# A change to a kernel

A Trainium2 kernel in raw Bass. Each change is traced through the code before it is run; then its result is given, and at the end why.

## The inputs

From the reference program:

~~~python
D_MODEL = 1024
BATCH = 1
SEQ = 512
DEPTH = 2
DEC_BATCH = 1
DEC_SEQ = 32
PAST_LEN = 256
CHUNK = 64
HEAD_DIM = 64
H_A = 8
H_B = 4
H_C = 16
D_A = H_A * HEAD_DIM
D_B = H_B * 2 * HEAD_DIM
D_C = H_C * HEAD_DIM
IN_AB = 3 * D_A + 3 * D_B
IN_C = 3 * D_C + H_C
A_LEFT_CHUNKS = 8
A_PAST = A_LEFT_CHUNKS * CHUNK
A_BAND = A_PAST + CHUNK
REL_CLIP = 128
D_FF = 2816
N_SUB = 3
MACARON_W = 0.5
Q_BLOCK = 128
EPS = 1e-6
NEG_INF = -1e30
FORGET_BIAS_INIT = 3.0
ATTN_SCALE = HEAD_DIM ** -0.5
kernel_name = 'hybrid_chunk_stream_encoder_step'
_drawn_inputs = setup_inputs
def setup_inputs(seed: int = 0) -> dict:
    key = jax.random.key(seed)
    ks = jax.random.split(key, 32)
    n_even = (DEPTH + 1) // 2
    n_odd = DEPTH // 2
    a_win = min(A_PAST, PAST_LEN)
    def nrm(k, shape, s):
        return jax.random.normal(k, shape, jnp.float32) * s
    return {
        'x_prompt': nrm(ks[0], (BATCH, SEQ, D_MODEL), 1.0),
        'x_sample': nrm(ks[1], (DEC_BATCH, DEC_SEQ, D_MODEL), 1.0),
        'c_prompt': nrm(ks[2], (BATCH, D_MODEL), 1.0),
        'c_sample': nrm(ks[3], (DEC_BATCH, D_MODEL), 1.0),
        'cache_a_k': nrm(ks[4], (n_even, DEC_BATCH, a_win, H_A, HEAD_DIM), 1.0),
        'cache_a_v': nrm(ks[5], (n_even, DEC_BATCH, a_win, H_A, HEAD_DIM), 1.0),
        'cache_b_k': nrm(ks[6], (n_even, DEC_BATCH, PAST_LEN, H_B, 2 * HEAD_DIM), 1.0),
        'cache_b_v': nrm(ks[7], (n_even, DEC_BATCH, PAST_LEN, H_B, 2 * HEAD_DIM), 1.0),
        'cache_c_k': nrm(ks[8], (n_odd, DEC_BATCH, PAST_LEN, H_C, HEAD_DIM), 1.0),
        'cache_c_v': nrm(ks[9], (n_odd, DEC_BATCH, PAST_LEN, H_C, HEAD_DIM), 1.0),
        'cache_c_logf': jax.nn.log_sigmoid(FORGET_BIAS_INIT + nrm(ks[10], (n_odd, DEC_BATCH, PAST_LEN, H_C), 1.0)),
        'w_ada': nrm(ks[11], (DEPTH, D_MODEL, 3 * N_SUB * D_MODEL), 0.1 * D_MODEL ** -0.5),
        'b_ada': nrm(ks[12], (DEPTH, 3 * N_SUB * D_MODEL), 0.02),
        'norm_pre': 1.0 + nrm(ks[13], (DEPTH, N_SUB, D_MODEL), 0.05),
        'norm_post': 1.0 + nrm(ks[14], (DEPTH, N_SUB, D_MODEL), 0.05),
        'ffn_w_gate': nrm(ks[15], (DEPTH, 2, D_MODEL, D_FF), D_MODEL ** -0.5),
        'ffn_w_up': nrm(ks[16], (DEPTH, 2, D_MODEL, D_FF), D_MODEL ** -0.5),
        'ffn_w_down': nrm(ks[17], (DEPTH, 2, D_FF, D_MODEL), D_FF ** -0.5),
        'w_in_ab': nrm(ks[18], (n_even, D_MODEL, IN_AB), D_MODEL ** -0.5),
        'w_out_ab': nrm(ks[19], (n_even, D_A + D_B, D_MODEL), (D_A + D_B) ** -0.5),
        'relpos_a': nrm(ks[20], (n_even, H_A, 2 * REL_CLIP + 1), 0.2),
        'lambda_b': nrm(ks[21], (n_even, 4, HEAD_DIM), 0.1),
        'subln_b': 1.0 + nrm(ks[22], (n_even, 2 * HEAD_DIM), 0.05),
        'w_in_c': nrm(ks[23], (n_odd, D_MODEL, IN_C), D_MODEL ** -0.5),
        'b_f': FORGET_BIAS_INIT + nrm(ks[24], (n_odd, H_C), 0.5),
        'w_out_c': nrm(ks[25], (n_odd, D_C, D_MODEL), D_C ** -0.5),
    }
def setup_inputs(seed=0):
    import zlib
    import numpy as np
    out = dict(_drawn_inputs(seed))
    spreads = {}
    factors = {'relpos_a': 2.927}
    for name, (base, spread) in spreads.items():
        noise = np.random.default_rng([zlib.crc32(name.encode()), seed]).standard_normal(out[name].shape)
        drawn = base * np.exp(spread * noise) if base else spread * noise
        out[name] = __import__('jax').numpy.asarray(drawn.astype(out[name].dtype))
    for name, factor in factors.items():
        out[name] = (out[name] * factor).astype(out[name].dtype)
    return out
~~~

## The kernel

This version passes the check below. Parts that the changes do not touch are left out, as marked.

~~~python
from contextlib import ExitStack
import numpy as np
import concourse.bass as bass
from concourse import mybir
F32 = mybir.dt.float32
F32R = mybir.dt.float32r
I32 = mybir.dt.int32
ALU = mybir.AluOpType
ACT = mybir.ActivationFunctionType
AX = mybir.AxisListType
P = 128
DM = 1024
KT = DM // P
SEQ, DEC, PAST = 512, 32, 256
TOK = SEQ + DEC
# ... lines 16 to 18 left out
FT = D_FF // P
DK = FT // 2
# ... lines 21 to 26 left out
PSLOTS = 4
# ... lines 28 to 30 left out
NRAW, NHL = 4, 2
KIND = ["ffn", "ab", "ffn", "ffn", "c", "ffn"]
JOB = 512
JOB_U = 4
JOBS = 2 * 9 * DM // JOB
# ... lines 36 to 44 stand in the diff
LIN_STEPS = 12
class Stream:
    def __init__(self):
        self.units = []
        self.used = [0] * NRAW
# ... lines 50 to 52 left out
    def add(self, name, n, split=True, ring=NRAW):
        self.first[name] = len(self.units)
        for k in range(n):
            slot = k % ring if ring != NRAW else (self.start + k) % NRAW
            prev = self.last[slot]
            self.used[slot] += 1
# ... lines 59 to 64 left out
def plan():
    s = Stream()
    s.add("ada_start", JOB_U * FIRST_JOBS, split=False)
    for j, kind in enumerate(KIND):
        if kind == "ffn":
            for seg, job in enumerate((True, False)):
                for t in range(GU_TRIPS[j][seg]):
                    for name in TRIP[job]:
                        s.add(f"gu{j}_{seg}_{t}_{name}", 1, split=not name.startswith("ada"))
            s.add(f"out{j}", 2 * KT)
        else:
            if kind == "c":
                s.add("forget", 1)
            s.add(f"qkv{j}", 3 * KT, ring=3)
            s.add(f"out{j}", KT)
        if j + 1 < NSUB:
            s.add(f"gap{j}", JOB_U * GAP_JOBS, split=False)
    return s
def unit_at(s, run, k, i=None, step=0, count=1):
    n = (s.first[run] if isinstance(run, str) else run) + k
    def prev_split(m):
        idx = s.units[m][2]
# ... lines 87 to 98 stand in the diff
    di = us[1][2] - us[0][2] if count > 1 and idx is not None else 0
# ... lines 100 to 109 stand in the diff
    return unit_at(s, first, 0, i, len(trip), GU_TRIPS[j][seg] - 1)
def program(nc, ins, outs):
    (x_prompt, x_sample, c_prompt, c_sample, ca_k, ca_v, cb_k, cb_v, cc_k, cc_v, cc_logf,
     w_ada, b_ada, norm_pre, norm_post, ffn_wg, ffn_wu, ffn_wd, w_in_ab, w_out_ab, relpos,
     lambda_b, subln_b, w_in_c, b_f, w_out_c) = ins
    (y_p, y_s, pa_k, pa_v, pb_k, pb_v, pc_k, pc_v, pc_lf, sa_k, sa_v, sb_k, sb_v, sc_k, sc_v, sc_lf) = outs
    ws = plan()
    def colblocks(w):
        return w.rearrange("(k p) (f n) -> f p k n", p=P, n=P)
    ada_d = [w_ada[l].rearrange("(u k p) (c n) -> c u p k n", p=P, n=JOB, k=2) for l in range(2)]
    mod_dram = nc.dram_tensor("mod_rows", (2, JOBS * JOB), F32, kind="Internal").ap()
# ... lines 121 to 142 left out
    with ExitStack() as ctx:
        def sem(name):
            return ctx.enter_context(nc.semaphore(name))
        cursor = [((nc.sbuf_base + 63) // 64) * 64]
        def sb_at(name, shape, dt, offset):
            return nc.alloc_sbuf_tensor_at(name, shape, dt, offset=offset)
        def size(shape):
            return int(np.prod(shape[1:])) * 4
        def sb(name, shape, dt=F32):
            t = sb_at(name, shape, dt, cursor[0])
            cursor[0] += (size(shape) + 31) // 32 * 32
            return t
        raw = sb("raw", [P, NRAW, DK, P])
        w_hi = sb("w_hi", [P, NHL, DK, P], F32R)
        w_lo = sb("w_lo", [P, NHL, DK, P], F32R)
        x = sb("x", [P, KT, TOK])
        h_at = cursor[0]
        h_hi = sb("h_hi", [P, KT, TOK], F32R)
        h_lo = sb("h_lo", [P, KT, TOK], F32R)
# ... lines 162 to 170 stand in the diff
        warm = sb("warm", [P, NSUB])
        silu_c = sb("silu_c", [P, KT, 2])
        mod_out = sb("mod_out", [2, JOB])
        mod_in = sb("mod_in", [48, P])
# ... lines 175 to 188 left out
        act_hi = sb("act_hi", [P, FT, TOK], F32R)
# ... lines 190 to 200 left out
        cursor[0] = union
# ... lines 202 to 220 left out
        cursor[0] = mixer_top
# ... lines 222 to 224 left out
        clf_nat = sb("clf_nat", [P, 2, 16])
        bf_col = sb("bf_col", [16, 1])
        logf = sb("logf", [16, TOK])
        decay = sb("decay", [16, SEQ + PAST + DEC])
# ... lines 229 to 233 left out
        ones16 = sb_at("ones16", [16, TOK], F32, mixer_top + 4 * 2176)
        lin = ctx.enter_context(nc.psum_tensor("lin", [P, 4, 512], F32))
        ps_s = ctx.enter_context(nc.psum_tensor("ps_s", [P, 2, 512], F32))
        ps_t = ctx.enter_context(nc.psum_tensor("ps_t", [P, 512], F32))
# ... lines 238 to 250 left out
        raw_in = [sem(f"raw_in{k}") for k in range(NRAW)]
        unit_done = sem("unit_done")
        hi_done = sem("hi_done")
        hi_half = sem("hi_half")
        lo_done = sem("lo_done")
# ... lines 256 to 264 left out
        prod_done = sem("prod_done")
        act_hi_done = sem("act_hi_done")
# ... lines 267 to 276 left out
        t_done = sem("t_done")
        t_done_p = sem("t_done_p")
        h_done_p = sem("h_done_p")
        h_done = sem("h_done")
# ... lines 281 to 286 stand in the diff
        mod_turned = sem("mod_turned")
        coef = sem("coef")
        kv_evac = sem("kv_evac")
        tr_ps = sem("tr_ps")
# ... lines 291 to 318 left out
        fl_done = sem("fl_done")
# ... lines 320 to 359 left out
        class Stage:
# ... lines 361 to 374 left out
            def ev(self):
                return off[self.kind]["ev"] + 3 * self.st + 6 * self.ii
# ... lines 377 to 381 left out
            def unit(self, k):
                run = "qkv1" if self.kind == "ab" else "qkv4"
                if self.i is None:
                    return unit_at(ws, run, 3 * self.st + k)
                return unit_at(ws, run, 3 * self.st + k, self.i, 6, self.trips)
        def stages(eng, kind, emit, after_first=None):
            emit(Stage(kind, 0))
            if after_first is not None:
# ... lines 390 to 393 left out
            emit(Stage(kind, 7))
            emit(Stage(kind, 8))
        def settle(eng):
            eng.sem_inc(settled, 1)
# ... lines 398 to 407 stand in the diff
            found = []
            for s in range(STEPS + 2):
                if st.new is not None and s in (5, 9, 12):
                    found.append((s, "turn"))
                j = s - lag
                if st.att is not None and 0 <= j < 10 and (st.att != "b" or j % 2):
                    found.append((s, "probs"))
            return found
        def ffn_index(j):
            return KIND[:j].count("ffn")
        def segments(eng, j, emit):
            for seg, n in enumerate(GU_TRIPS[j]):
                if n:
                    t0 = GU_TRIPS[j][0] * seg
                    loop(eng, n - 1, lambda i, seg=seg, t0=t0: emit(seg, i, t0, False))
                    emit(seg, n - 1, t0, True)
        def after_up(w_split, j, seg, i, a, last):
# ... lines 425 to 431 stand in the diff
                w_split(unit_at(ws, f"out{j}", 0), DK)
        def first_of(j):
            return first_gu(j) if KIND[j] == "ffn" else unit_at(ws, "forget" if KIND[j] == "c" else f"qkv{j}", 0)
        def first_gu(j):
            seg = 0 if GU_TRIPS[j][0] else 1
            return unit_at(ws, f"gu{j}_{seg}_0_gate0", 0)
        def next_down(j, i, a):
            return unit_at(ws, f"out{j}", 2 * a + 2, i, 4, KT // 2 - 1)
        def by_vector(n):
            return n > QT and (n - QT) % 2 == 0
        def copies_to(n):
            return sum(by_vector(q) == by_vector(n) for q in range(n + 1))
        def keys(t):
# ... lines 445 to 461 stand in the diff
            sp.dma_start(c_rows[8:16, :], c_sample.rearrange("g (k p) -> (g k) p", p=P)).then_inc(const_in, 16)
            for k, src in enumerate((norm_pre, norm_post)):
                sp.dma_start(norm_rows[48 * k:48 * k + 48, :],
                             src.rearrange("l s (k p) -> (l s k) p", p=P)).then_inc(const_in, 16)
            for l in range(2):
                sp.dma_start(ada_rows[:, l, :], b_ada[l].rearrange("(f p) -> f p", p=P)).then_inc(const_in, 16)
            sp.dma_start(x_nat[:, 0:QT, :], x_prompt[0].rearrange("(t q) n -> q t n", q=P)).then_inc(x_in, 16)
            sp.dma_start(x_nat[0:DEC, QT, :], x_sample[0]).then_inc(x_in, 16)
            for n in range(FIRST_JOBS):
                for k in range(JOB_U):
                    load_ada(unit_at(ws, "ada_start", JOB_U * n + k), 0, n, k)
            for j, kind in enumerate(KIND):
                if kind == "ffn":
                    for seg, n in enumerate(GU_TRIPS[j]):
# ... lines 476 to 509 left out
                if j + 1 < NSUB:
                    for k in range(JOB_U * GAP_JOBS):
                        if j == 0 and k == JOB_U:
                            sp.wait_ge(rel_dram, 32)
                            sp.wait_ge(mean_done, 2)
                            for hd in range(8):
                                src = bass.AP(rel_scratch.tensor, 384 * P * hd + P - 1, [[384 - 1, P], [1, 2 * P]])
                                sp.dma_start(rel_bias[:, hd, :], src).then_inc(rel_loaded, 16)
                        layer, job = divmod(GAP_JOB0[j] + k // JOB_U, JOBS // 2)
                        load_ada(unit_at(ws, f"gap{j}", k), layer, job, k % JOB_U)
            for n in range(2 * (QT + 1)):
                a, t = divmod(n, QT + 1)
                c = slice(a * SEQ, a * SEQ + DM // 2)
                sp.wait_ge(nat_v if by_vector(n) else nat_a, copies_to(n))
                if t < QT:
                    sp.dma_start(y_p[0, t * P:(t + 1) * P, c], x_nat[:, t, c]).then_inc(stored, 16)
                else:
                    sp.dma_start(y_s[0, :, c], x_nat[0:DEC, t, c]).then_inc(stored, 16)
            sp.wait_ge(stored, 32 * (QT + 1))
            for par in range(2):
                sp.wait_ge(kv_stored[par], 64 * 8)
            sp.wait_ge(lf_stored, 32)
        @block.gpsimd
        def _(pool):
            nc.gpsimd.memset(ident[:], 0.0).then_inc(pool_const, 1)
# ... lines 535 to 548 left out
            def store_job(job):
                pool.wait_ge(job_copied, job + 1)
                settle(pool)
                pool.dma_start(mod_dram[:, bass.ds(job * JOB, JOB)], mod_out[:, :]).then_inc(job_stored, 16)
# ... lines 553 to 561 left out
            def post_norm(j):
                pool.wait_ge(rstd_done, 2 * j + 2)
                pool.wait_ge(y_copied, 1 + 8 * (j + 1))
                for m in POOL_Y:
                    nc.gpsimd.tensor_tensor(y[:, m, :], y[:, m, :], rstd[:], ALU.mult).then_inc(y_norm_p, 1)
            def pre_norm(j):
                pool.wait_ge(rstd_done, 2 * j + 1)
                pool.wait_ge(coef, coef_ready[j])
                for m in sorted(POOL_X + POOL_H):
                    if m in POOL_X:
                        pool.wait_ge(h_lo_done, 8 * j + m - 3)
                        nc.gpsimd.tensor_tensor(slot4(m), x[:, m, :], rstd[:], ALU.mult).then_inc(t_done_p, 1)
# ... lines 574 to 629 left out
            pool.dma_start(clf_nat[:], cc_logf[0, 0].rearrange("(t q) h -> q t h", q=P)).then_inc(fl_in, 16)
            pool.dma_start(bf_col[:], b_f.rearrange("a h -> h a")).then_inc(fl_in, 16)
            pool.wait_ge(fl_done, FL_DECAY)
            pool.dma_start(dec_scratch[:, :], decay[:]).then_inc(fl_dram, 16)
# ... lines 634 to 642 left out
        def _(pe):
            def products(u, out, k, moving_hi, moving_lo, first, last):
                hl = u["hl"]
# ... lines 646 to 652 left out
            def unit(u, out, tiles, hi, lo, k0=0, first=True, last=True, gradual=None):
                pe.wait_ge(lo_done, u["idx"] + 1)
                for k in range(tiles):
                    if gradual is not None:
# ... lines 657 to 659 left out
                m.then_inc(unit_done, 1)
            def ada_unit(u, k, job, out=ps_t[0:2, :]):
                if k == 0 and job >= FIRST_JOBS:
                    pe.wait_ge(job_copied, job)
                pe.wait_ge(raw_in[u["slot"]], u["landed"])
                w = raw[:, u["slot"], 0:KT, :].rearrange("p (k a) n -> p k (a n)", k=2)
                for t in range(2):
# ... lines 667 to 672 stand in the diff
                    q = 2 * (JOB // P * n + b)
                    m = nc.tensor.transpose(ps_o[:, q:q + 2], mod_out[:, b * P:(b + 1) * P], ident[0:2, 0:2])
                m.then_inc(mod_turned if n == FIRST_JOBS - 1 else first_turned, 1)
            def turn_mod(j):
                pe.wait_ge(mod_loaded, 32 * (j + 1))
                n = 48 if j + 1 < NSUB else 16
                nc.tensor.transpose(ps_o[:, 0:n], mod_in[0:n, :], ident[0:n, 0:n]).then_inc(mod_turned, 1)
            def mean(src, first, last):
                for a in range(2):
                    m = nc.tensor.matmul(ps_s[:, a, 0:HALF], mean_w[:], src[:, a * HALF:(a + 1) * HALF],
# ... lines 683 to 704 left out
            nc.tensor.transpose(ps_s[:, 0, 16:112], norm_rows[:], ident[0:96, 0:96]).then_inc(const_tr, 1)
            nc.tensor.transpose(ps_s[:, 1, 0:72], ada_rows[:, 0, :], ident[0:72, 0:72])
            nc.tensor.transpose(ps_s[:, 1, 72:144], ada_rows[:, 1, :], ident[0:72, 0:72]).then_inc(const_tr, 1)
            pe.wait_ge(x_in, 32)
            for m in range(KT):
# ... lines 710 to 713 left out
                nc.tensor.transpose(lin[:, 2 * (m % 2) + 1, 0:DEC], x_nat[0:DEC, QT, m * P:(m + 1) * P],
                                    ident[0:DEC, 0:DEC]).then_inc(xt_ps, 1)
# ... lines 716 to 725 left out
            def stage(st):
# ... lines 727 to 730 left out
                def lin_chunk(s, half):
# ... lines 732 to 734 left out
                    if part == 0 and half == 0:
                        pe.wait_ge(lo_done, u["idx"] + 1)
                        if k == 2 or st.st > 0:
                            pe.wait_ge(kv_evac, evs + (0, -1, 1)[k])
                        elif k == 1 and st.kind == "c":
                            pe.wait_ge(fl_done, 1)
                    kt = 2 * part + half
                    if st.st == 0 and k == 0 and st.i is None and (st.kind == "ab"):
                        pe.wait_ge(h_lo_done, 8 + kt + 1)
                    m = products(u, out, kt, h_hi[:, kt, :], h_lo[:, kt, :], kt == 0, kt == KT - 1)
                    if kt == KT - 1:
# ... lines 746 to 755 stand in the diff
                    elif step == 9:
                        pe.wait_ge(kv_evac, evs + 2)
                        src = vT[:, :]
                    n = tr_plan(st).index((step, "turn"))
                    wait_tr(base + n)
                    if step in (5, 9):
                        for t in range(QT):
                            m = nc.tensor.transpose(ps_t[:, t * P:(t + 1) * P], src[:, t * P:(t + 1) * P], ident[:])
                    else:
                        pe.wait_ge(cache_k[new], 16 * (st.same_new + 1))
                        nc.tensor.transpose(ps_t[0:DEC, 0:P], kT[:, new, SEQ:TOK], ident[:])
                        nc.tensor.transpose(ps_t[0:DEC, P:2 * P], vT[:, SEQ:TOK], ident[:])
                        for c in range(2):
                            m = nc.tensor.transpose(ps_t[:, (2 + c) * P:(3 + c) * P], ck_nat[:, new, c, :], ident[:])
# ... lines 770 to 793 left out
                def transpose_probs(j, q):
                    t = order[j][0]
                    slot = (j - 1 if att == "b" else j) % PSLOTS
# ... lines 797 to 836 left out
                def turn_out(q):
# ... lines 838 to 841 left out
                    nc.tensor.transpose(ps_o[:, (2 + q % 2) * P:(2 + q % 2) * P + r], o_nat[0:r, q % 2, :],
                                        ident[0:r, 0:r]).then_inc(ot_ps, 1)
# ... lines 844 to 862 left out
            for j, kind in enumerate(KIND):
                if kind == "ffn":
                    def gu(seg, i, t0, j=j, first=False):
                        base = FT * ffn_index(j)
                        for name in TRIP[seg == 0]:
# ... lines 868 to 874 stand in the diff
                            pe.wait_ge(prod_done if up else gate_read, base + f)
                            unit(u, int(up), KT, h_hi, h_lo, gradual=8 * j if first and name == "gate0" else None)
                    n_job, n_plain = GU_TRIPS[j]
                    gu(0 if n_job else 1, 0, 0, first=True)
# ... lines 879 to 888 left out
                    def down(i, j=j):
                        for k in range(4):
                            m = 2 * i + k // 2
                            if k % 2 == 0:
                                pe.wait_ge(y_copied, 1 + 8 * j + m - 1)
                            unit(unit_at(ws, f"out{j}", k, i, 4, KT // 2), k // 2, DK, act_hi, act_lo,
                                 k0=DK * (k % 2), first=k % 2 == 0, last=k % 2 == 1)
                    loop(pe, KT // 2, down)
# ... lines 897 to 906 stand in the diff
                        for t in range(QT + 1):
                            m = nc.tensor.transpose(ps_s[0:rows(t), 0, 16 * t:16 * t + 16],
                                                    logf[:, t * P:t * P + rows(t)], ident[0:16, 0:16])
                        m.then_inc(fl_ps, 1)
                        for t in range(QT + 1):
                            t0 = t * P if t < QT else SEQ + PAST
                            m = nc.tensor.transpose(ps_s[0:rows(t), 1, 16 * t:16 * t + 16],
                                                    decay[:, t0:t0 + rows(t)], ident[0:16, 0:16])
# ... lines 915 to 917 left out
                    if kind == "ab":
                        for hd in range(4):
# ... lines 920 to 925 left out
                            nc.tensor.transpose(ps_s[:, 1, 0:DEC], b_nat[0:DEC, hd, QT, :],
                                                ident[0:DEC, 0:DEC]).then_inc(ot_ps, 1)
# ... lines 928 to 949 left out
        def _(act):
            def w_split(u, tiles):
                act.wait_ge(raw_in[u["slot"]], u["landed"])
                act.wait_ge(unit_done, u["hl_free"])
                nc.scalar.activation(w_hi[:, u["hl"], 0:tiles, :], raw[:, u["slot"], 0:tiles, :], ACT.Copy)\
                    .then_inc(hi_done, 1)
            def half_split(u, half, halves):
                if half == 0:
                    act.wait_ge(raw_in[u["slot"]], u["landed"])
                    act.wait_ge(unit_done, u["hl_free"])
# ... lines 960 to 962 left out
            def std(n):
# ... lines 964 to 966 left out
                nc.scalar.activation(two(rstd[:]), ps_s[:, :, 0:HALF], ACT.Sqrt, bias=eps[:, 0:1]).then_inc(std_done, 1)
# ... lines 968 to 978 left out
            def hidden(j):
                own = KT - len(POOL_H)
                act.wait_ge(coef, coef_ready[j])
                for m in range(KT):
# ... lines 983 to 995 left out
                    nc.scalar.activation(h_hi[:, m, :], h, ACT.Copy).then_inc(h_hi_done, 1)
            def square_out(j, m, a, u):
                act.wait_ge(unit_done, u["n"] + 1)
                act.wait_ge(sq_added, 8 * j + 1 + m - 1)
                nc.scalar.activation(two(work[:, a, :]), pair(a), ACT.Square).then_inc(sq_done, 1)
            def copy_job(u, job):
                act.wait_ge(unit_done, u["n"] + 1)
                if isinstance(job, int) and job < FIRST_JOBS:
                    act.wait_ge(first_turned, job)
                else:
                    act.wait_ge(job_stored, 16 * (job - FIRST_JOBS))
                    act.wait_ge(mod_turned, 1)
                src = start_bank(job) if isinstance(job, int) and job < FIRST_JOBS else ps_t[0:2, :]
                nc.scalar.activation(mod_out[:, :], src, ACT.Copy).then_inc(job_copied, 1)
# ... lines 1010 to 1012 left out
            nc.scalar.activation(silu_c[:].rearrange("p k g -> p g k"),
                                 ps_s[:, 0, 0:16].rearrange("p (g k) -> p g k", g=2), ACT.Silu).then_inc(silu_c_done, 1)
# ... lines 1015 to 1023 left out
            def stage(st):
# ... lines 1025 to 1027 left out
                def evac(k):
                    u = st.unit(k)
                    act.wait_ge(unit_done, u["n"] + 1)
# ... lines 1031 to 1033 left out
                def empty_turn(step):
                    n = plan_t.index((step, "turn"))
                    act.wait_ge(tr_ps, st.at("tr") + n + 1)
                    if step in (5, 9):
# ... lines 1038 to 1040 left out
                        nc.scalar.activation(dst, ps_t[:, :], ACT.Copy).then_inc(tr_out, 1)
                    else:
                        nc.scalar.activation(k_nat[0:DEC, st.new, QT, :], ps_t[0:DEC, 0:P], ACT.Copy)
                        nc.scalar.activation(v_nat[0:DEC, st.new, QT, :], ps_t[0:DEC, P:2 * P], ACT.Copy)
                        nc.scalar.activation(ckT[:, st.new, :], ps_t[:, 2 * P:4 * P], ACT.Copy).then_inc(tr_out, 1)
                def empty_probs(j, q, lag):
# ... lines 1047 to 1050 left out
                    if t < QT:
                        nc.scalar.activation(probsT[:, q % 2, 0:t + 1, :].rearrange("p b n -> p (b n)"),
                                             ps_t[:, 0:(t + 1) * P], ACT.Copy).then_inc(tr_out, 1)
# ... lines 1054 to 1065 left out
                def out_hi(q):
# ... lines 1067 to 1069 left out
                    nc.scalar.activation(o_hi[:, st.tile_of(-1), t * P:t * P + r],
                                         ps_o[:, (2 + q % 2) * P:(2 + q % 2) * P + r], ACT.Copy).then_inc(o_hi_done, 1)
# ... lines 1072 to 1100 left out
            for j, kind in enumerate(KIND):
                if kind == "ffn":
                    base = FT * ffn_index(j)
# ... lines 1104 to 1108 left out
                    def gu(seg, i, t0, last, j=j, base=base):
                        for a in range(2):
                            f = 2 * (i + t0) + a
                            w_split(gu_unit(ws, j, seg, f"up{a}", i), KT)
# ... lines 1113 to 1122 stand in the diff
                    def down(i, last=False, j=j):
                        for a in range(2):
                            w_split(unit_at(ws, f"out{j}", 2 * a + 1, i, 4, KT // 2 - 1), DK)
                            if not (last and a == 1):
                                w_split(next_down(j, i, a), DK)
                            square_out(j, 2 * i + a, a, unit_at(ws, f"out{j}", 2 * a + 1, i, 4, KT // 2 - 1))
                    with act.Fori(0, KT // 2 - 1) as i:
                        down(i)
                    warm_sqrt(j)
                    down(KT // 2 - 1, last=True)
# ... lines 1133 to 1138 stand in the diff
                        nc.scalar.activation(l_t[:], u_t[:], ACT.Ln).then_inc(fl_act, 1)
                    def empty_forget():
                        for n, (dst, k) in enumerate(((lf_nat, 0), (dqT, 1))):
                            act.wait_ge(fl_ps, 2 + n)
                            nc.scalar.activation(dst[:, 0:QT, :], ps_s[:, k, 0:64].rearrange("p (t h) -> p t h", h=16),
                                                 ACT.Copy).then_inc(fl_act, 1)
                            nc.scalar.activation(dst[0:DEC, QT, :], ps_s[0:DEC, k, 64:80], ACT.Copy).then_inc(fl_act, 1)
                    stages(act, kind, stage, empty_forget if kind == "c" else None)
                    if kind == "ab":
# ... lines 1148 to 1151 left out
                        for hd in range(4):
                            act.wait_ge(ot_ps, 20 + 2 * hd + 1)
                            nc.scalar.activation(o_hi[:, 4 + hd, 0:SEQ], ps_s[:, 0, :], ACT.Copy).then_inc(o_hi_done, 1)
# ... lines 1155 to 1177 left out
        def _(dve):
            def w_split(u, tiles):
                dve.wait_ge(hi_done, u["idx"] + 1)
                nc.vector.tensor_tensor(w_lo[:, u["hl"], 0:tiles, :], raw[:, u["slot"], 0:tiles, :],
                                        w_hi[:, u["hl"], 0:tiles, :].bitcast(F32), ALU.subtract).then_inc(lo_done, 1)
            def half_split(u, half, halves):
                dve.wait_ge(*((hi_done, u["idx"] + 1) if half else (hi_half, halves + 1)))
                t = slice(4 * half, 4 * half + 4)
                i = nc.vector.tensor_tensor(w_lo[:, u["hl"], t, :], raw[:, u["slot"], t, :],
                                            w_hi[:, u["hl"], t, :].bitcast(F32), ALU.subtract)
                if half:
                    i.then_inc(lo_done, 1)
            coef_n = [0]
            def step(ins):
# ... lines 1192 to 1197 stand in the diff
            def gain(a, j):
                return norms[:, a, j, :].rearrange("p (k o) -> p k o", o=1).broadcast_to([P, KT, 2])
            def coef_in(j):
                dve.wait_ge(mod_turned, j + 1)
                dve.wait_ge(h_hi_done, 8 * j)
                src = mod_ps[:, 8:24, :] if j > 0 else mod_ps0
                step(nc.vector.tensor_tensor(co_tmp[:], src, bias(j, 0, 16), ALU.add))
                step(nc.vector.tensor_copy(co_shift[:], co_tmp[:, 0:KT, :]))
                step(nc.vector.scalar_tensor_tensor(co_scale[:], co_tmp[:, KT:2 * KT, :], 1.0, gain(0, j), ALU.add, ALU.mult))
                assert coef_n[0] == coef_ready[j], (j, coef_n[0], coef_ready[j])
# ... lines 1208 to 1219 left out
            def pre_norm(j):
                if j > 0:
                    inverse(2 * j + 1)
                for m in range(KT + 1):
                    if m == 1 and j > 0:
                        w_split(first_of(j), KT)
                    if m < KT and m not in POOL_X:
                        if m >= 4:
                            dve.wait_ge(h_lo_done, 8 * j + m - 3)
                        nc.vector.tensor_tensor(slot4(m), x[:, m, :], rstd[:], ALU.mult).then_inc(t_done, 1)
# ... lines 1230 to 1233 left out
            def post_norm(j):
# ... lines 1235 to 1237 left out
                for m in range(KT + 1):
                    if m < KT and m not in POOL_Y:
                        nc.vector.tensor_tensor(y[:, m, :], y[:, m, :], rstd[:], ALU.mult).then_inc(y_norm, 1)
# ... lines 1241 to 1249 left out
            def take_out(j, m, a, last):
                dve.wait_ge(sq_done, sq_base[j] + m + 1)
                nc.vector.tensor_copy(two(y[:, m, :]), pair(a)).then_inc(y_copied, 1)
                if not last:
                    dve.wait_ge(sq_added, 8 * j + 1 + m)
                    nc.vector.tensor_tensor(sq_sum[:], sq_sum[:], work[:, a, :], ALU.add).then_inc(sq_added, 1)
            dve.wait_ge(silu_c_done, 1)
            nc.vector.tensor_copy(norms[:].rearrange("p a s k -> p (a s k)"), ps_s[:, 0, 16:112]).then_inc(vec_const, 1)
            dve.wait_ge(const_tr, 2)
            nc.vector.tensor_copy(ada_b[:].rearrange("p l f -> p (l f)"), ps_s[:, 1, 0:144]).then_inc(vec_const, 1)
            dve.wait_ge(vec_const, 2)
            for m in range(KT):
                dve.wait_ge(xt_ps, m + 1)
# ... lines 1263 to 1268 stand in the diff
            nc.vector.tensor_reduce(lam[:, 0:2], lam_p, AX.X, ALU.add).then_inc(lam_done, 1)
            inverse(1)
            dve.wait_ge(lam_done, 3)
            step(nc.vector.tensor_tensor(lam[:, 4:5], lam[:, 3:4], lam[:, 2:3], ALU.subtract))
            step(nc.vector.tensor_scalar(lam[:, 7:8], lam[:, 4:5], -LAM_INIT, None, ALU.add))
            step(nc.vector.tensor_scalar(sub_g[:], sub_g[:], 1.0 - LAM_INIT, None, ALU.mult))
# ... lines 1275 to 1279 left out
            w_split(first_of(0), KT)
            pre_norm(0)
            def stage(st):
# ... lines 1283 to 1326 left out
                def combine(q):
# ... lines 1328 to 1331 left out
                    nc.vector.tensor_scalar(probs[0:r, b, 0:n], probs[0:r, b, 0:n], row_inv[0:r, 2 * q + 1:2 * q + 2],
                                            lam[0:r, 7:8], ALU.mult, ALU.mult).then_inc(comb_half, 1)
                    dve.wait_ge(comb_half, st.at("comb") + q + 1)
                    nc.vector.scalar_tensor_tensor(probs[0:r, a, 0:n], probs[0:r, a, 0:n], row_inv[0:r, 2 * q:2 * q + 1],
                                                   probs[0:r, b, 0:n], ALU.mult, ALU.add).then_inc(comb_done, 1)
                def take(j, q):
# ... lines 1338 to 1348 left out
                    nc.vector.tensor_scalar(o_nat[0:r, nq % 2, HD * hh:HD * hh + HD],
                                            ps_o[0:r, (q % 2) * P:(q % 2) * P + HD], row_inv[0:r, j:j + 1],
                                            None, ALU.mult).then_inc(o_read, 1)
# ... lines 1352 to 1377 left out
            def forget_gate():
                count = [0]
                def fl(ins, wait=True):
                    count[0] += 1
                    ins.then_inc(fl_done, 1)
                    if wait:
                        dve.wait_ge(fl_done, count[0])
                dve.wait_ge(fl_in, 32)
                dve.wait_ge(unit_done, unit_at(ws, "forget", 0)["n"] + 1)
                fl(nc.vector.tensor_scalar(two(z_t[:]), pair(1)[0:16], bf_col[:, 0:1], None, ALU.add))
                fl(nc.vector.scalar_tensor_tensor(e_t[:], z_t[:], -1.0, z_t[:], ALU.mult, ALU.min))
                dve.wait_ge(fl_act, 1)
                fl(nc.vector.tensor_scalar(u_t[:], e_t[:], 1.0, None, ALU.add))
                fl(nc.vector.scalar_tensor_tensor(logf[:], u_t[:], -1.0, e_t[:], ALU.add, ALU.subtract))
                dve.wait_ge(fl_act, 2)
                fl(nc.vector.reciprocal(u_t[:], u_t[:]))
                fl(nc.vector.tensor_tensor(logf[:], logf[:], u_t[:], ALU.mult))
                fl(nc.vector.tensor_tensor(l_t[:], l_t[:], logf[:], ALU.subtract))
                fl(nc.vector.scalar_tensor_tensor(logf[:], z_t[:], 0.0, l_t[:], ALU.min, ALU.subtract))
                fl(nc.vector.memset(ones16[:], 1.0))
                fl(nc.vector.tensor_tensor_scan(decay[:, 0:SEQ], ones16[:, 0:SEQ], logf[:, 0:SEQ], 0.0,
                                                ALU.mult, ALU.add), False)
# ... lines 1400 to 1406 stand in the diff
                                           ALU.subtract))
                assert count[0] == FL_DECAY
            def coefs_after(j):
                if j + 1 < NSUB:
                    coef_in(j + 1)
                coef_gate(j)
            for j, kind in enumerate(KIND):
                if kind == "ffn":
                    base = FT * ffn_index(j)
                    def gu(seg, i, t0, last, j=j, base=base):
                        for a in range(2):
# ... lines 1418 to 1424 stand in the diff
                            nc.vector.tensor_tensor(two(prod[:, a, :]), two(work[:, a, :]), pair(1), ALU.mult)\
                                .then_inc(prod_done, 1)
                            dve.wait_ge(act_hi_done, base + f + 1)
                            dve.wait_ge(prod_done, base + f + 1)
                            nc.vector.tensor_tensor(act_lo[:, f, :], prod[:, a, :], act_hi[:, f, :].bitcast(F32),
                                                    ALU.subtract).then_inc(act_lo_done, 1)
                    segments(dve, j, gu)
                    if j == 0:
                        w_split(unit_at(ws, f"out{j}", 0), DK)
# ... lines 1434 to 1447 left out
                else:
                    if kind == "ab":
                        dve.wait_ge(rel_loaded, 16 * 8)
                        dve.wait_ge(pool_const, 11)
                        step(nc.vector.memset(rel_bias[0:HD, :, 2 * P - HD:2 * P], NEG))
                        step(nc.vector.tensor_copy(dist[:], dist_i[:]))
                        step(nc.vector.scalar_tensor_tensor(dist[:], dist[:], -1.0, dist[:], ALU.mult, ALU.max))
                        step(nc.vector.memset(dist[0:HD, SEQ - HD:SEQ], 1e35))
                        nc.vector.memset(b_sq[:], 1.0).then_inc(b_inv, 1)
# ... lines 1457 to 1462 stand in the diff
                        dve.wait_ge(b_std, 1)
                        nc.vector.reciprocal(b_sq[:].rearrange("p h t -> p (h t)"), b_sq[:].rearrange("p h t -> p (h t)"))\
                            .then_inc(b_inv, 1)
                        dve.wait_ge(b_inv, 2)
                        for hd in range(5):
                            if hd < 4:
                                for t in range(QT + 1):
                                    r = rows(t)
                                    i = nc.vector.scalar_tensor_tensor(b_nat[0:r, hd, t, :], b_nat[0:r, hd, t, :],
                                                                       b_sq[0:r, hd, t:t + 1], sub_g[0:r, :],
                                                                       ALU.mult, ALU.mult)
# ... lines 1474 to 1509 left out
def kernel(**inputs):
# ... lines 1511 to 1514 left out
    for name in _INS:
        a = np.ascontiguousarray(inputs[name])
        arrays[f"in_{name}"] = a
        ins.append(nc.dram_tensor(f"in_{name}", a.shape, mybir.dt.from_np(a.dtype), kind="ExternalInput").ap())
# ... lines 1519 to 1522 left out
~~~

## The check

Each version is built for the chip and then run in the instruction-level simulator with its race detector on. The run must end, and the outputs must be finite and agree with the reference within bounds. A version can fail by a data race, a semaphore race, a deadlock, NaN or inf, wrong values, a read of memory that it has not written, or a refusal by the build. The simulator fills memory that was never written with NaN and refuses most reads of bytes that still belong to an earlier tile.

## Change 1, to the kernel above

~~~diff
--- before.py
+++ after.py
@@ -36,9 +36,10 @@
 FIRST_JOBS = 2 * DM // JOB
 GU_TRIPS = {0: (10, 1), 2: (6, 5), 3: (6, 5), 5: (0, 11)}
 GU_JOB0 = {0: 4, 2: 18, 3: 26, 5: 36}
+ACC0 = {0: 0, 2: 10, 3: 16}
 GAP_JOBS = 2
 GAP_JOB0 = {0: 14, 1: 16, 2: 24, 3: 32, 4: 34}
-TRIP = {True: ["gate0", "ada0", "up0", "ada1", "gate1", "ada2", "ada3", "up1"],
+TRIP = {True: ["gate0", "ada0", "up0", "ada1", "gate1", "ada2", "up1", "ada3"],
         False: ["gate0", "up0", "gate1", "up1"]}
 FL_DECAY = 14
 STEPS = 14
@@ -87,12 +88,17 @@
         if idx is None or idx < NHL:
             return 0
         return 1 + next(q for q in range(m, -1, -1) if s.units[q][2] == idx - NHL)
+    def raw_free(m):
+        prev = s.units[m][3]
+        if prev is None:
+            return 0, 0
+        return (prev + 1, 0) if s.units[prev][2] is None else (0, s.units[prev][2] + 1)
     slot, use, idx, prev = s.units[n]
     if i is None or isinstance(i, int):
         n += step * (i or 0)
         slot, use, idx, prev = s.units[n]
         return dict(n=n, slot=slot, landed=16 * use, idx=idx, hl=None if idx is None else idx % NHL,
-                    raw_free=0 if prev is None else prev + 1, hl_free=prev_split(n))
+                    raw_free=raw_free(n), hl_free=prev_split(n))
     trips = [n + step * t for t in range(count)]
     us = [s.units[t] for t in trips]
     du = us[1][1] - us[0][1] if count > 1 else 0
@@ -100,10 +106,13 @@
     for t, u in enumerate(us):
         assert u[0] == slot and u[1] == use + du * t
         assert idx is None or (u[2] == idx + di * t and u[2] % NHL == idx % NHL)
-    raw = max((0 if u[3] is None else u[3] + 1) - step * t for t, u in enumerate(us))
+    raw = []
+    for v in zip(*(raw_free(m) for m in trips)):
+        slope = max(0, v[-1] - v[-2]) if count > 1 else 0
+        raw.append(max(0, max(w - slope * t for t, w in enumerate(v))) + slope * i if any(v) else 0)
     hlf = max(prev_split(m) - step * t for t, m in enumerate(trips))
     return dict(n=n + step * i, slot=slot, landed=16 * (use + du * i), idx=None if idx is None else idx + di * i,
-                hl=None if idx is None else idx % NHL, raw_free=max(raw, 0) + step * i, hl_free=max(hlf, 0) + step * i)
+                hl=None if idx is None else idx % NHL, raw_free=tuple(raw), hl_free=max(hlf, 0) + step * i)
 def gu_unit(s, j, seg, name, i, more=0):
     trip = TRIP[seg == 0]
     first = s.first[f"gu{j}_{seg}_0_{name}"] + more
@@ -162,9 +171,12 @@
         y = sb_at("y", [P, KT, TOK], F32, h_at)
         work = sb("work", [P, 2, TOK])
         prod = sb("prod", [P, 2, TOK])
+        acc_at = cursor[0]
         sq_sum = sb("sq_sum", [P, TOK])
         rstd = sb("rstd", [P, TOK])
+        acc = sb_at("acc", [P, 2, JOB], F32, acc_at)
         ident = sb("ident", [P, P])
+        pick = sb("pick", [P, 4])
         mean_w = sb("mean_w", [P, P])
         causal = sb("causal", [P, P])
         eps = sb("eps", [P, 1])
@@ -281,6 +293,7 @@
         h_hi_done = sem("h_hi_done")
         h_lo_done = sem("h_lo_done")
         first_turned = sem("first_turned")
+        acc_step = sem("acc_step")
         job_copied = sem("job_copied")
         job_stored = sem("job_stored")
         mod_loaded = sem("mod_loaded")
@@ -398,10 +411,12 @@
         def next_unit(st):
             return st.unit(3) if st.st < 7 else None
         def split_next(half_split, st, s):
+            if st.kind == "c" and st.i is None and st.st == 0 and s < 2:
+                return
             if st.new is not None and s >= 0 and s % 4 < 2 and s < 10:
                 u = st.unit(s // 4 + 1) if s < 8 else next_unit(st)
                 if u is not None:
-                    halves = st.ev() - (st.kind == "c") + s // 4
+                    halves = st.ev() - 2 * (st.kind == "c") + s // 4
                     half_split(u, s % 4, halves)
         def tr_plan(st):
             lag = 3 if st.att == "b" else 2
@@ -425,7 +440,7 @@
             if a == 0:
                 w_split(gu_unit(ws, j, seg, "gate1", i), KT)
             elif not last:
-                w_split(gu_unit(ws, j, seg, "up1", i, 1), KT)
+                w_split(gu_unit(ws, j, seg, "gate0", i, len(TRIP[seg == 0])), KT)
             elif seg == 0 and GU_TRIPS[j][1]:
                 w_split(unit_at(ws, f"gu{j}_1_0_gate0", 0), KT)
             elif j > 0:
@@ -445,17 +460,21 @@
             return (t + 1) * P if t < QT else PAST + DEC
         def rows(t):
             return P if t < QT else DEC
-        coef_ready = {0: 6}
+        coef_ready = {0: 8}
         for n in range(1, NSUB):
             coef_ready[n] = coef_ready[n - 1] + 3 + (0 if n == 1 else 3 if KIND[n - 2] == "ffn" else 2) \
                 + (4 if KIND[n - 1] == "ab" else 0)
         @block.sync
         def _(sp):
+            def slot_free(u):
+                for signal, value in zip((unit_done, lo_done), u["raw_free"]):
+                    if not isinstance(value, int) or value > 0:
+                        sp.wait_ge(signal, value)
             def load(u, src, tiles, cols=P):
-                sp.wait_ge(unit_done, u["raw_free"])
+                slot_free(u)
                 sp.dma_start(raw[:, u["slot"], 0:tiles, 0:cols], src).then_inc(raw_in[u["slot"]], 16)
             def load_ada(u, layer, job, k):
-                sp.wait_ge(unit_done, u["raw_free"])
+                slot_free(u)
                 sp.dma_start(raw[:, u["slot"], 0:KT, :].rearrange("p (k a) n -> p k (a n)", k=2),
                              ada_d[layer][job, k]).then_inc(raw_in[u["slot"]], 16)
             sp.dma_start(c_rows[0:8, :], c_prompt.rearrange("g (k p) -> (g k) p", p=P)).then_inc(const_in, 16)
@@ -667,6 +686,16 @@
                     kt = 2 * k + t
                     m = nc.tensor.matmul(out, silu_c[:, kt, :], w[:, t, :], start=kt == 0, stop=kt == KT - 1)
                 m.then_inc(unit_done, 1)
+            def acc_unit(u, k, job, nth):
+                pe.wait_ge(acc_step, 16 * nth + 4 * (k + 1))
+                if k < JOB_U - 1:
+                    pe.wait_ge(unit_done, u["n"])
+                    pe.sem_inc(unit_done, 1)
+                    return
+                pe.wait_ge(job_copied, job)
+                for g in range(2):
+                    m = nc.tensor.matmul(ps_t[0:2, :], pick[:, 2 * g:2 * g + 2], acc[:, g, :], start=g == 0, stop=g == 1)
+                m.then_inc(unit_done, 1)
             def turn_first(n):
                 pe.wait_ge(job_copied, n + 1)
                 for b in range(JOB // P):
@@ -746,10 +775,8 @@
                         m.then_inc(unit_done, 1)
                 def turn(step):
                     new, base = st.new, st.at("tr")
-                    if st.st == 0 and st.kind == "ab" and step == 5:
-                        pe.wait_ge(job_copied, GAP_JOB0[0] + GAP_JOBS)
-                    if st.st == 0 and st.kind == "c" and step == 5:
-                        pe.wait_ge(fl_done, FL_DECAY - 2)
+                    if st.st == 0 and step == 5:
+                        pe.wait_ge(job_copied, GAP_JOB0[0 if st.kind == "ab" else 3] + GAP_JOBS)
                     if step == 5:
                         pe.wait_ge(kv_evac, evs + 1)
                         src = kT[:, new, :]
@@ -868,7 +895,7 @@
                             u = unit_at(ws, ws.first[f"gu{j}_{seg}_0_{name}"], 0, i, len(TRIP[seg == 0]),
                                         GU_TRIPS[j][seg])
                             if name.startswith("ada"):
-                                ada_unit(u, int(name[3]), GU_JOB0[j] + i)
+                                acc_unit(u, int(name[3]), GU_JOB0[j] + i, ACC0[j] + i)
                                 continue
                             f = 2 * (i + t0) + int(name[-1])
                             up = name.startswith("up")
@@ -897,10 +924,9 @@
                 else:
                     if kind == "c":
                         unit(unit_at(ws, "forget", 0), 1, KT, h_hi, h_lo, gradual=8 * j)
-                        pe.wait_ge(job_copied, GAP_JOB0[3] + GAP_JOBS)
                         pe.wait_ge(fl_in, 32)
                         for t in range(2):
-                            m = nc.tensor.transpose(ps_t[0:16, t * P:(t + 1) * P], clf_nat[:, t, :], ident[:])
+                            m = nc.tensor.transpose(ps_s[0:16, 0, t * P:(t + 1) * P], clf_nat[:, t, :], ident[:])
                         m.then_inc(fl_ps, 1)
                     def turn_forget():
                         pe.wait_ge(fl_done, FL_DECAY)
@@ -1113,10 +1139,10 @@
                             act.wait_ge(unit_done, gu_unit(ws, j, seg, f"gate{a}", i)["n"] + 1)
                             nc.scalar.activation(two(work[:, a, :]), pair(0), ACT.Silu).then_inc(gate_read, 1)
                             after_up(w_split, j, seg, i, a, last)
+                            act.wait_ge(prod_done, base + f + 1)
+                            nc.scalar.activation(act_hi[:, f, :], prod[:, a, :], ACT.Copy).then_inc(act_hi_done, 1)
                             if a == 1 and seg == 0:
                                 copy_job(gu_unit(ws, j, seg, "ada3", i), GU_JOB0[j] + i)
-                            act.wait_ge(prod_done, base + f + 1)
-                            nc.scalar.activation(act_hi[:, f, :], prod[:, a, :], ACT.Copy).then_inc(act_hi_done, 1)
                     segments(act, j, gu)
                     if j == 0:
                         w_split(unit_at(ws, "out0", 0), DK)
@@ -1133,6 +1159,7 @@
                 else:
                     if kind == "c":
                         w_split(unit_at(ws, "qkv4", 0), KT)
+                        w_split(unit_at(ws, "qkv4", 1), KT)
                         act.wait_ge(fl_done, 2)
                         nc.scalar.activation(e_t[:], e_t[:], ACT.Exp).then_inc(fl_act, 1)
                         act.wait_ge(fl_done, 3)
@@ -1192,6 +1219,18 @@
                 ins.then_inc(coef, 1)
                 coef_n[0] += 1
                 dve.wait_ge(coef, coef_n[0])
+            def accumulate(u, k, nth):
+                dve.wait_ge(raw_in[u["slot"]], u["landed"])
+                w = raw[:, u["slot"], 0:KT, :].rearrange("p (k a) n -> p k (a n)", k=2)
+                for r in range(4):
+                    kt, g = 2 * k + r // 2, r % 2
+                    if kt == 0:
+                        i = nc.vector.tensor_scalar(acc[:, g, :], w[:, 0, :], silu_c[:, 0, g:g + 1], None, ALU.mult)
+                    else:
+                        dve.wait_ge(acc_step, 16 * nth + 4 * k + r - 1)
+                        i = nc.vector.scalar_tensor_tensor(acc[:, g, :], w[:, r // 2, :], silu_c[:, kt, g:g + 1],
+                                                           acc[:, g, :], ALU.mult, ALU.add)
+                    i.then_inc(acc_step, 1)
             def bias(j, c, n):
                 f0 = (3 * (j % 3) + c) * KT
                 return ada_b[:, j // 3, f0:f0 + n].rearrange("p (k o) -> p k o", o=1).broadcast_to([P, n, 2])
@@ -1263,6 +1302,8 @@
                 nc.vector.tensor_copy(x[:, m, 0:SEQ], lin[:, 2 * (m % 2), :])
                 nc.vector.tensor_copy(x[:, m, SEQ:TOK], lin[:, 2 * (m % 2) + 1, 0:DEC]).then_inc(x_ready, 1)
             dve.wait_ge(lam_landed, 32)
+            step(nc.vector.memset(pick[:], 0.0))
+            step(nc.vector.memset(pick[:, 0:4:3], 1.0))
             lam_p = sq_sum[:, 0:2 * HD].rearrange("p (a d) -> p a d", a=2)
             nc.vector.tensor_tensor(lam_p, lam_in[:, 0:4:2, :], lam_in[:, 1:4:2, :], ALU.mult).then_inc(lam_done, 1)
             dve.wait_ge(lam_done, 1)
@@ -1400,7 +1441,7 @@
                 fl(nc.vector.tensor_tensor_scan(decay[:, SEQ + PAST:], ones16[:, 0:DEC], logf[:, SEQ:TOK], 0.0,
                                                 ALU.mult, ALU.add), False)
                 dve.wait_ge(fl_ps, 1)
-                fl(nc.vector.tensor_tensor_scan(decay[:, SEQ:SEQ + PAST], ones16[:, 0:PAST], ps_t[0:16, 0:PAST], 0.0,
+                fl(nc.vector.tensor_tensor_scan(decay[:, SEQ:SEQ + PAST], ones16[:, 0:PAST], ps_s[0:16, 0, 0:PAST], 0.0,
                                                 ALU.mult, ALU.add))
                 fl(nc.vector.tensor_copy(l_t[:, 0:1], decay[:, SEQ + PAST - 1:SEQ + PAST]))
                 fl(nc.vector.tensor_scalar(decay[:, SEQ:SEQ + PAST], decay[:, SEQ:SEQ + PAST], l_t[:, 0:1], None,
@@ -1418,7 +1459,13 @@
                             f = 2 * (i + t0) + a
                             u = gu_unit(ws, j, seg, f"up{a}", i)
                             w_split(u, KT)
+                            if seg == 0:
+                                if a == 0:
+                                    dve.wait_ge(unit_done, gu_unit(ws, j, seg, "gate0", i)["n"])
+                                accumulate(gu_unit(ws, j, seg, f"ada{2 * a}", i), 2 * a, ACC0[j] + i)
                             after_up(w_split, j, seg, i, a, last)
+                            if seg == 0:
+                                accumulate(gu_unit(ws, j, seg, f"ada{2 * a + 1}", i), 2 * a + 1, ACC0[j] + i)
                             dve.wait_ge(gate_read, base + f + 1)
                             dve.wait_ge(unit_done, u["n"] + 1)
                             dve.wait_ge(act_lo_done, base + f)
@@ -1457,6 +1504,7 @@
                         dve.wait_ge(b_inv, 1)
                     else:
                         w_split(unit_at(ws, "qkv4", 0), KT)
+                        w_split(unit_at(ws, "qkv4", 1), KT)
                         forget_gate()
                     stages(dve, kind, stage)
                     if kind == "ab":
~~~

### Trace

**Step 1. Inventory of the diff.**
- `ACC0`; `TRIP[True]` swaps `up1` and `ada3`.
- `raw_free` becomes a pair (unit_done, lo_done), fitted as a line inside loops.
- `acc` [P,2,512] F32 is laid over `sq_sum` and `rstd`; `pick` [P,4] and semaphore `acc_step` are new.
- `split_next` skips s<2 in stage 0 of "c"; `halves` drops by one more in all stages of "c".
- `after_up` names the next `gate0` by trip length; `coef_ready[0]` goes 6→8.
- SP uses `slot_free`; PE gains `acc_unit`.
- `turn` step 5 waits job_copied for both mixers and drops `fl_done, FL_DECAY - 2`; the clf transposes move from `ps_t` to `ps_s` bank 0, and the scan reads there.
- ACT's `copy_job` moves behind `act_hi`; ACT and DVE split qkv4 unit 1 before the forget gate.
- DVE gains `accumulate`, the pick memsets and a unit_done wait.

**Step 2. Ring slots and early release of raw.** An eight-unit trip starting at G in slot s is gate0 s, ada0 s+1, up0 s+2, ada1 s+3, gate1 s, ada2 s+1, up1 s+2, ada3 s+3. A split unit's raw bytes are read by ACT (w_hi) and by DVE's subtract. The subtract waits `hi_done` and increments `lo_done`, so `lo_done >= idx+1` covers both readers; PE products take `w_hi`/`w_lo`, not raw. An ada slot is released by unit_done: DVE reads, `acc_step`, PE's `wait_ge(acc_step, 16 * nth + 4 * (k + 1))`, then the increment, then SP. That chain has no gap.

**Step 3. Can the fitted line be too low, or too high and hang?** The intercept is the maximum of w − slope·t, so it is never too low. For ada0, later trips need G−2+8t. If trip 0 has 0 there, it waits G−2, for units already ahead of it in order. For segment 1 after segment 0, gate0 has lo values g−1, then g+1, g+5: slope 4, intercept g−1. Trip t then waits for gate1 of trip t−1, which SP already loaded. gate1 there gives g+4t, the previous up1, also loaded. A mixed slot such as up1 has unit_done (G,0,0,…): slope 0, constant G. Every such wait names an earlier unit, whose work needs no later load.

**Step 4. hl_free with ada3 last.** In segment 1, up0 may wait unit_done ≥ G+4i, and for trip 0 that includes ada3 of the last job trip. ACT issues that split after `copy_job`, which has already waited ada3's n+1. No cycle arises.

**Step 5. One job trip on all engines.** DVE: split up0, wait unit_done ≥ G, acc ada0, split gate1, acc ada1, product 0, split up1, acc ada2, split next gate0, acc ada3, product 1. PE: gate0, ada0, up0, ada1, gate1, ada2, up1, ada3.
- Does the next gate0's load hang? SP must first load ada3, which needs ada1's increment; DVE has accumulated ada1 and up0 is finished by then. The load itself needs lo_done of an earlier unit. ACT's split needs gate1 finished, and PE's gate1 needs its own split, which DVE does before acc ada1, then ada1 and gate_read.
- Does product 1 hang? up1 needs ada2, accumulated before the gate0 split.
- `copy_job` after product 1 needs ada3, which needs acc_step and `job_copied >= job`. Job 4 has four copies before it; the middle trip i=5 is job 9; the last, 13, has thirteen. The trip completes.

**Step 6. Counts of acc_step and unit_done.** Each job adds 16. The op at 4k+r depends on the one two earlier, so the wait 4k+r−1 is exact: r=2, k=0 waits 1. `ACC0` is 0, 10, 16 for 10, 6, 6 trips. For k<3 PE waits unit_done ≥ n before `sem_inc`. That matters because the PSUM page of the Trainium skill warns that a sequencer increment does not show that earlier matmuls completed. The wait supplies completion, so unit_done keeps one order.

**Step 7. acc between jobs.** The kt==0 writes have no acc_step wait. They follow `wait_ge(unit_done, gate0 n)`, and previous ada3 is unit n−1, so its two matmuls have finished reading acc. ps_t reuse is held by `wait_ge(job_copied, job)`.

**Step 8. acc over sq_sum and rstd.** Two tensors of 544·4 = 2176 bytes give 4352; acc takes 4096, so it fits, and acc[:,1] reaches rstd. Could Pool still be reading rstd in `pre_norm(j)` on trip 0? The unit_done wait does not cover that. DVE's up0 split before it waits hi_done, issued by ACT in `gu`. If ACT's `hidden(j)` precedes the segments, as the h values that gate0 needs suggest, ACT has consumed every Pool product by then. The call site is in lines left out. After the segments, `take_out` and `std` follow out units whose unit_done lies beyond acc's last matmul.

Is sq_sum zeroed before the segments? `take_out` adds into it from m=0 behind `sq_added >= 8 * j + 1`. The instruction supplying that increment is left out; if it ran before `gu`, acc would spoil the sum. The printed lines do not settle this.

**Step 9. Arithmetic and operands.** `w` is [P,2,512], kt = 2k + r//2, the same mapping as `ada_unit`. `pick[:, 0:4:3]` sets columns 0 and 3, so the two matmuls put the partition sums of acc[:,0] in row 0 and of acc[:,1] in row 1. 512 fp32 columns fill one bank. The scalar is a [P,1] fp32 pointer; silu_c was awaited through `silu_c_done`. The two pick `step` calls explain 6→8, and later entries are relative. Growth is 32 bytes.

**Step 10. Forget path.** ps_s bank 0 was last read by ACT's `std` for pre_norm(4). PE's forget unit with `gradual` needs h_lo, which descends from that read. Next write to ps_s is `turn_forget`, behind `fl_done, FL_DECAY`, after the scan; stage 0 has no attention. The scan has one PSUM input. The removed fl_done wait protected only ps_t's scan data; gap jobs 32 and 33 in ps_t are now covered by `job_copied` ≥ 34 at step 5, its first use in the mixer.

**Step 11. Early split of qkv4 unit 1.** Its hl_free is the forget unit, which needs only h and its own split. DVE reaches `fl_done` 1 afterwards, and ACT's wait for fl_done 2 comes after both splits. Unit 2's `halves` is 24−2+1 = 23, taking ab's 23 half splits as the start; both engines skip the same s<2.

**Step 12. Weighing.** Counts, releases and engine order all close. The riskiest new access is acc over rstd and sq_sum: for rstd, the hi_done wait in `w_split(u, KT)` before accumulate closes it, given hidden(j) ahead of the segments; for sq_sum the zeroing place is unseen and remains the main doubt. The forecast is a pass.

Verdict before the run: it passes the check (chance of passing: 68 in 100).

### Result

The version passed the check.

## Why change 1 passed

A near version failed with a semaphore race:

~~~text
SemaphoreRace: PE (I-1736) increments semaphore 104:unit_done from 17 to 18 and is not ordered after Activation (I-9392)'s wait for it >= 17, which can be met by PE (I-1734) (incremented it to 17) and also by this update: on hardware the wait may pass after either.
~~~

From that version to this one:

~~~diff
--- before.py
+++ after.py
@@ -690,4 +690,5 @@
                 pe.wait_ge(acc_step, 16 * nth + 4 * (k + 1))
                 if k < JOB_U - 1:
+                    pe.wait_ge(unit_done, u["n"])
                     pe.sem_inc(unit_done, 1)
                     return
~~~

The easiest place to break is `acc_unit`. For the first three ada units PE runs no matmul, only `pe.sem_inc(unit_done, 1)`, yet `unit_done` must keep counting units in order. The line that keeps it right is `pe.wait_ge(unit_done, u["n"])`. The near version lacks it, and that line is the whole difference.

The message fits the first trip of sublayer 0. `ada_start` holds `JOB_U * FIRST_JOBS` = 4 · 4 = 16 units, so gate0 is n=16 and its last matmul takes the count to 17, which is ACT's `gate0` wait `["n"] + 1`. Unit ada0 has n=17, and its bare increment makes 18. Without the wait nothing orders that increment after gate0's matmul or after ACT's wait, so either update could meet ACT's wait for 17, and ACT could read the gate's bank before gate0 finished. With it, PE holds until 17 is reached.

The rule comes from the message and from the PSUM page of the Trainium skill: a sequencer-only increment waits for dispatch, not completion. The page's example is a nop, but it lists sem ops with nop as sequencer-only instructions, so `sem_inc` falls under it. The fourth ada unit increments from a matmul, and PE matmuls complete in program order.

On a chip. No chip run of this version is shown, and a pass in the simulator leaves that open.

The trace in hindsight. The forecast was right. Step 6 decided it: it states that the wait before `sem_inc` supplies completion, which is just what the near run lacked.

Recounted and holding: 16 per job on `acc_step`, the 4352 and 4096 bytes, job_copied 34, and 23 half splits if `off` gives 24.

Steps 3, 8, 10 and 11 rest partly on left-out lines: the ring start in `Stream`, the call to `hidden(j)` and the zeroing of `sq_sum`, the calls of `std`, and the table `off`. The pass settles step 8's open doubts for this simulated run: laying `acc` over `sq_sum` and `rstd` raced with nothing and left the sums right.

To carry over. When a unit's matmuls are replaced by a bare `sem_inc` on a counter that earlier matmuls also increment, check that the engine first waits for the count those matmuls will reach, or that the increment is otherwise ordered after those matmuls or after every wait that they meet.
